# A change to a kernel

A Trainium2 kernel in Tile for eight cores. Each change is traced through the code before it is run; then its result is given, and at the end why.

## The inputs

From the reference program:

~~~python
D_MODEL = 1024
BATCH = 1
SEQ = 1024
DEPTH = 2
HEAD_DIM = 64
ROPE_THETA = 500000.0
ROT_DIM = HEAD_DIM // 4
GRID_W = 64
EPS = 1e-6
NEG_INF = -1e30
QBLK = 128
A_HEADS = 3 * D_MODEL // (4 * HEAD_DIM)
A_WIDTH = A_HEADS * HEAD_DIM
A_PATTERNS = ((128, 1), (512, 4), (2048, 16))
B_GROUP_DIM = 64
B_GROUPS = D_MODEL // (4 * B_GROUP_DIM)
B_WIDTH = B_GROUPS * B_GROUP_DIM
B_CHUNK = 128
EVEN_IN = 3 * A_WIDTH + 2 * B_WIDTH
C_HEADS = D_MODEL // (2 * HEAD_DIM)
C_Q_RANK = D_MODEL // 4
C_KV_RANK = D_MODEL // 8
C_NOPE = HEAD_DIM
C_ROPE = HEAD_DIM // 2
C_V = HEAD_DIM
D_HEADS = D_MODEL // (2 * HEAD_DIM)
D_KV_HEADS = 2
D_GROUP = D_HEADS // D_KV_HEADS
D_THETA = 10000.0
ODD_IN = C_Q_RANK + C_KV_RANK + C_ROPE + (D_HEADS + 2 * D_KV_HEADS) * HEAD_DIM
N_EXPERTS = 16
EC_FACTOR = 2
EXPERT_FF = 512
kernel_name = "hybrid_dilated_gmlp_mla_axialgqa_ecmoe_encoder"
~~~

The reference program's inputs, by name, type and shape, before any split over the cores:

~~~text
x: bfloat16 [1, 1024, 1024]
norm_mix: bfloat16 [2, 1024]
norm_ffn: bfloat16 [2, 1024]
even_w_in: bfloat16 [1, 1024, 2816]
even_gmlp_norm: bfloat16 [1, 4, 64]
even_w_spatial: bfloat16 [1, 4, 128, 128]
even_b_spatial: bfloat16 [1, 4, 128]
even_w_out: bfloat16 [1, 1024, 1024]
odd_w_in: bfloat16 [1, 1024, 1184]
odd_cq_norm: bfloat16 [1, 256]
odd_w_cq_up: bfloat16 [1, 256, 768]
odd_ckv_norm: bfloat16 [1, 128]
odd_w_ckv_up: bfloat16 [1, 128, 1024]
odd_dq_norm: bfloat16 [1, 64]
odd_dk_norm: bfloat16 [1, 64]
odd_w_out: bfloat16 [1, 1024, 1024]
moe_w_router: bfloat16 [2, 1024, 16]
moe_w_gate: bfloat16 [2, 16, 1024, 512]
moe_w_up: bfloat16 [2, 16, 1024, 512]
moe_w_down: bfloat16 [2, 16, 512, 1024]
final_norm: bfloat16 [1024]
~~~

## The kernel

This version passes the check below. Parts that the changes do not touch are left out, as marked.

~~~python
import math
import ml_dtypes
import numpy as np
import concourse.bass as bass
from concourse import mybir
from concourse.replica_groups import get_cc_xor_peer_info
F16, F32, BF = mybir.dt.float16, mybir.dt.float32, mybir.dt.bfloat16
AF, OP, AX = mybir.ActivationFunctionType, mybir.AluOpType, mybir.AxisListType
G = [list(range(8))]
DEBUG = False
DBG = []
A_ID, B2, B3 = 0.72021484375, 0.96240234375, 1.525390625
NEG = -60000.0
EPS = 1e-6
def input_shard_spec():
    e = (None, ("core_a", "core_b", "hbm"), None, None)
    return {"moe_w_gate": e, "moe_w_up": e, "moe_w_down": e}
def win(t):
    return max(0, 128 * t - 32), min(512, 128 * t + 160)
def chunk_of(r):
    return 2 * (r % 4) + r // 4
def tables():
# ... lines 23 to 34 left out
    def freq(theta, r):
        half = r // 2
        return np.power(np.float32(theta), -np.arange(half, dtype=np.float32) * np.float32(2.0 / r)).astype(np.float32)
    def cs(pos, f):
        ang = (pos.astype(np.float32)[:, None] * f[None, :]).astype(np.float32)
        return np.cos(ang).astype(np.float32), np.sin(ang).astype(np.float32)
# ... lines 41 to 59 left out
def kernel(tc, ins, outs):
    nc = tc.nc
    out = outs[0]
    V, S, T, P_, D = nc.vector, nc.scalar, nc.tensor, nc.gpsimd, nc.sync
    dbg_on = DEBUG
    def dump(name, ap):
        if dbg_on:
            h = nc.dram_tensor(name, list(ap.shape), ap.dtype)
            nc.sync.dma_start(out=h[tuple(slice(None) for _ in ap.shape)], in_=ap)
            DBG.append(name)
# ... lines 70 to 76 left out
    def coll(dst, src, **kw):
        with tc.collective(replica_groups=G, shared_outs=[dst], sems=1) as cc:
            (r,) = cc.sems
            inc = cc.remote_dma_broadcast_einops(dst, src, remote_sem=r, **kw)
            cc.wait_inc(r, inc, acquire=[dst])
    def ag(dst, src):
        coll(dst, src, repeat="R p f -> S p R f")
    def a2a(dst, src):
        coll(dst, src, rearrange="R p S f -> S p R f")
    class Exchange:
        def __init__(self, outs_):
            self.co = tc.collective(replica_groups=G, shared_outs=outs_, sems=len(outs_))
            self.cc = self.co.__enter__()
            self.sems = list(self.cc.sems)
        def send(self, dst, src, **kw):
            r = self.sems.pop(0)
            inc = self.cc.remote_dma_broadcast_einops(dst, src, remote_sem=r, **kw)
            self.cc.wait_inc(r, inc, acquire=[dst])
            if not self.sems:
                self.co.__exit__(None, None, None)
        def a2a(self, dst, src):
            self.send(dst, src, rearrange="R p S f -> S p R f")
        def ag(self, dst, src):
            self.send(dst, src, repeat="R p f -> S p R f")
    SYNC = mybir.DependencyInfo(mybir.DependencyClass.Sync, mybir.DependencyReason.DATA)
    gate = [None]
    def ld(out, in_, eng=None):
        i = (eng or D).dma_start(out=out, in_=in_)
        if gate[0] is not None:
            tc.add_manual_dep(i.ins, gate[0].ins.name, SYNC, reason="load order")
        return i
    from contextlib import ExitStack
    with ExitStack() as top:
# ... lines 110 to 112 left out
        def ps2(dt=F32):
            cnt[0] += 1
            return pp.tile([128, 1024 if dt == F32 else 2048], dt, tag="b2", bufs=2, name=f"pb{cnt[0]}")
        def ps1(dt=F32):
            cnt[0] += 1
            return pp.tile([128, 512 if dt == F32 else 1024], dt, tag="b1", bufs=4, name=f"pa{cnt[0]}")
        c16 = P0.tile([128, 4, 128], F16, name="c16t")
        c32 = P0.tile([128, 160], F32, name="c32t")
        xz = P0.tile([128, 1024], BF, name="xz")
        idb = P0.tile([128, 128], BF, name="idb")
        xres = [P0.tile([128, 1024], F32, name=f"xr{i}") for i in range(2)]
        ones16 = P0.tile([128, 8], F16, name="ones16")
        zer16 = P0.tile([128, 8], F16, name="zer16")
        gbc = P0.tile([128, 4, 1024], BF, name="gbc")
        wr = P0.tile([128, 2, 8, 16], BF, name="wr")
        wr32 = P0.tile([128, 2, 8, 16], F32, name="wr32")
        ropes = P0.tile([128, 224], F32, name="ropes")
        gT24 = P0.tile([128, 24], F32, name="gT24")
        gT = P0.tile([128, 4, 128], F16, name="gT")
        mw = top.enter_context(tc.sbuf_pool(name="mw", bufs=6))
        id16, aid, tri, iota = c16[:, 0, :], c16[:, 1, :], c16[:, 2, :], c16[:, 3, :]
        idf, mhalf, later, tokid = c32[:, 0:128], c32[:, 128:144], c32[:, 144:152], c32[:, 152:160]
        wz = P0.tile([128, 512], F16, name="wz")
        P_.memset(wz[:], 0.0)
        def warm(n):
            p = ps1()
            for i in range(n):
                T.matmul(p[:], wz[:, 0:128], wz[:], start=True, stop=True)
        def load_expert(l, e, part=slice(0, 3)):
            w3 = []
            for n, k in (("moe_w_gate", 8), ("moe_w_up", 8), ("moe_w_down", 4))[part]:
                t = mw.tile([128, k, 4096 // k], BF, tag="mw", name=f"{n}{l}{e}")
                for j in range(2):
                    a = slice(j * k // 2, (j + 1) * k // 2)
                    ld(t[:, a], ins[n][l, e].rearrange("(a p) f -> p a f", p=128)[:, a])
                w3.append(t)
            return w3
        def rsq(pool, ms, n, name, inv=1.0, ms2=None):
            e = pool.tile([128, n], F32, name=name + "e")
            r = pool.tile([128, n], F32, name=name + "r")
            if ms2 is None:
                P_.tensor_scalar(e[:], ms, inv, EPS, OP.mult, OP.add)
            else:
                P_.tensor_scalar(e[:], ms, ms2, EPS, OP.add, OP.add)
            P_.tensor_tensor(r[:], e[:], mhalf[:, 0:n], OP.pow)
            return r
        def row_rstd(pool, x, name):
            ms = pool.tile([128, 2], F32, name=name + "m")
            junk = pool.tile([128, 512], BF, name=name + "j")
            for hf in range(2):
                S.activation(junk[:], x[:, 512 * hf:512 * hf + 512], AF.Square, scale=1.0 / 32, accum_out=ms[:, hf:hf + 1])
            return rsq(pool, ms[:, 0:1], 1, name, ms2=ms[:, 1:2])
        ET = mybir.EngineType
        top.enter_context(tc.manual_schedule(engines={ET.PE, ET.Activation, ET.DVE, ET.SP, ET.Pool}))
        THIRDS = [slice(0, 512), slice(512, 768), slice(768, 1024)]
        def front(l, xin, proj, hT):
            me_ = P0.tile([128, 6], F32, name=f"rfe{l}")
            ms = me_[:, 3:6]
            pts = {}
            def tr(i):
                c = THIRDS[i]
                pts[i] = ps1()
                for a in range(c.start // 128, c.stop // 128):
                    o = a * 128 - c.start
                    T.transpose(pts[i][:, o:o + 128], xin[:, a * 128:(a + 1) * 128], idf)
                n = c.stop - c.start
                (V.tensor_copy if i == 1 else S.copy)(hT[:, c], pts[i][:, 0:n])
            def sq(i):
                c = THIRDS[i]
                S.activation(xz[:, c], xin[:, c], AF.Square, scale=1.0 / 32, accum_out=ms[:, i:i + 1])
            def route(i):
                c = THIRDS[i]
                for a in range(c.start // 128, c.stop // 128):
                    T.matmul(pl[:, 0:16], hT[:, a * 128:(a + 1) * 128], wr32[:, l, a, :], start=(a == 0), stop=(a == 7))
# ... lines 187 to 209 left out
        with ExitStack() as ph:
            R1 = ph.enter_context(tc.sbuf_pool(name="r1", bufs=1))
            krecv = R1.tile([128, 8, 384], F16, name="krecv", tag="tk")
            qrecv = R1.tile([128, 8, 384], F16, name="qrecv", tag="tq")
            vrecv = R1.tile([128, 8, 390], F16, name="vrecv", tag="tv")
            KC = ph.enter_context(tc.sbuf_pool(name="kc", bufs=1))
            Kc = KC.tile([128, 2, 3, 512], F16, name="Kc")
            K2 = KC.tile([128, 2, 3, 512], F16, name="K2")
            Qd = KC.tile([128, 3, 512], F16, name="Qd")
            Q2 = KC.tile([128, 3, 512], F16, name="Q2")
            Vc = KC.tile([128, 2, 4, 3, 130], F16, name="Vc")
            mt = KC.tile([128, 1280], F16, name="mt")
            sv = KC.tile([128, 896], F16, name="sv")
            arecv = KC.tile([128, 8, 128], F16, name="arecv")
            arecv2 = KC.tile([128, 8, 64], F16, name="arecv2")
            AT = ph.enter_context(tc.sbuf_pool(name="at", bufs=2))
            ZP = ph.enter_context(tc.sbuf_pool(name="zp", bufs=1))
            winz = ZP.tile([128, 8, 512], BF, name="winz")
            wsp = ZP.tile([128, 4, 128], BF, name="wsp")
            bsp = ZP.tile([4, 128], BF, name="bsp")
            bs16 = ZP.tile([4, 128], F16, name="bs16")
            sel = ZP.tile([4, 256], F16, name="sel")
            gn = ZP.tile([128, 256], BF, name="gn")
# ... lines 233 to 235 left out
            xq = E0.tile([128, 1024], BF, name="xq")
            D.dma_start(out=xq[:], in_=ins["x"][0].rearrange("(t i b) d -> t b i d", b=2, i=128)[bass.ds(tt_, 1), bass.ds(bb_, 1)].rearrange("t b i d -> (t b i) d"))
            D.dma_start(out=c16[:], in_=c16_h[:, :, :])
            nm8 = E0.tile([24, 128], BF, name="nm8")
# ... lines 240 to 244 left out
            for i, (o, n) in enumerate(chunks):
                if i < 6:
                    w = mw.tile([128, 8, 512], BF, tag="mw", name=f"win{i}")
# ... lines 248 to 270 left out
            def xT(x, name, pool, mid=None, eng=V):
                p = ps1(BF)
                hi = pool.tile([128, 8, 128], F16, name=name + "h")
                lo = pool.tile([128, 8, 128], F16, name=name + "l")
                f = pool.tile([128, 8, 128], F32, name=name + "f", tag="xf")
# ... lines 276 to 290 left out
            rq8 = E0.tile([128, 1], F32, name="rq8")
            P_.tensor_scalar(rq8[:], rq[:], 0.125, None, OP.mult)
            kpay = E0.tile([128, 8, 3, 128], F16, name="kpay")
            qpay = E0.tile([128, 8, 3, 128], F16, name="qpay")
            vpay = E0.tile([128, 8, 3, 130], F16, name="vpay")
# ... lines 296 to 300 left out
            def proj(w, n, hi, lo):
                p = ps1()
                for a in range(8):
                    for j, x in enumerate((hi, lo)):
                        T.matmul(p[:, 0:n], x[:, a, :], w[:, a, 0:n], start=(a == 0 and j == 0), stop=(a == 7 and j == 1))
                return p
            offs = (bb_ * 4, (1 - bb_) * 4)
            def canon(dst, src, eng=V):
                for h in range(3):
                    eng.tensor_copy(dst[:, h, :].rearrange("p (t i) -> p t i", t=4), src[:, :, 128 * h:128 * h + 128])
            hls = {}
            def post_a(ci, p):
                f = E1.tile([128, 6, 64], F32, name="pf", tag="pf")
                hls[ci] = f
                return S.activation(f[:].rearrange("p h c -> p (h c)"), p[:, 0:384], AF.Copy, scale=(rq8 if ci in (2, 3) else rq)[:])
            def post_t(ci):
                pt = ps1(F16)
                for h in range(6):
                    T.transpose(pt[:, h * 128:(h + 1) * 128], hls[ci][:, h].rearrange("p j c -> p (j c)"), id16)
                hls[ci] = pt
            def post_rope(ci):
                f = hls[ci]
                A = E1.tile([128, 6, 16], F32, name="ra", tag="ra")
                B = E1.tile([128, 6, 16], F32, name="rb", tag="rb")
                V.tensor_tensor(A[:], f[:, :, 0:16], evt[:, 0:1, :].to_broadcast([128, 6, 16]), OP.mult)
                V.tensor_tensor(B[:], f[:, :, 0:16], evt[:, 1:2, :].to_broadcast([128, 6, 16]), OP.mult)
                V.tensor_tensor(f[:, :, 0:8], A[:, :, 0:8], B[:, :, 8:16], OP.subtract)
                V.tensor_tensor(f[:, :, 8:16], A[:, :, 8:16], B[:, :, 0:8], OP.add)
            def post_copy(ci):
                half, pt = ci % 2, hls[ci]
                pay = kpay if ci < 2 else qpay
                src = pt[:, 0:768].rearrange("p (g f) -> p g f", g=2)
                for b in range(2):
                    dst = pay[:, 4 * b + 2 * half:4 * b + 2 * half + 2].rearrange("p g h f -> p g (h f)")
                    i_ = (V.tensor_copy if b else S.copy)(dst, src)
                return i_
            def post_hl(ci):
                f = hls[ci]
                hl = E1.tile([128, 6, 2, 64], F16, name="hl", tag="hl")
                S.copy(hl[:, :, 0, :], f[:])
                V.tensor_tensor(hl[:, :, 1, :], f[:], hl[:, :, 0, :], OP.subtract)
                hls[ci] = hl
            def post_v(ci):
                half = ci % 2
                fg = hls[ci][:].rearrange("p (g h) c -> p g h c", g=2)
                for g in range(2):
                    s = 2 * half + g
                    S.copy(vpay[:, s, :, 0:64], fg[:, g])
                    V.tensor_tensor(vpay[:, s, :, 66:130], fg[:, g], vpay[:, s, :, 0:64], OP.subtract)
                sl = slice(2 * half, 2 * half + 2)
                V.tensor_copy(vpay[:, 4 + 2 * half:6 + 2 * half].rearrange("p s h f -> p (s h f)"), vpay[:, sl].rearrange("p s h f -> p (s h f)"))
# ... lines 352 to 354 left out
            def p5():
                nxt.append(proj(wch[5], 384, xqh, xql))
# ... lines 357 to 388 left out
            def pz_part(i):
                for a in (2 * i, 2 * i + 1):
                    for j, x in enumerate((xzh, xzl)):
                        T.matmul(pz[:, 0:512], x[:, a, :], winz[:, a, :], start=(a == 0 and j == 0), stop=(a == 7 and j == 1))
# ... lines 393 to 404 left out
            def load_wo():
                ld(WO[:, 8:10, :], wo[768:1024, :].rearrange("(a p) f -> p a f", p=128))
                wo4 = wo[0:768, :].rearrange("(g r) f -> r g f", r=192)
                ld(WO[:, 0:4, :], wo4[0:128])
                for j in range(2):
                    ld(WO[64 * j:64 * j + 64, 4:8, :], wo4[128:192])
                ld(gbc[:, 0, :], ins["norm_ffn"][0].partition_broadcast(128))
            ahl = R1.tile([128, 4, 6, 64], F16, name="ahl", tag="tk")
            avn = R1.tile([128, 4, 3, 128], F16, name="avn", tag="tq")
            apay = KC.tile([128, 8, 2, 64], F16, name="apay")
            apay2 = KC.tile([128, 8, 64], F16, name="apay2")
            mcs = {}
            def tsame(t):
                return slice(384 - 128 * t, 896 - 128 * t)
            def toth(t, base):
                a, z = win(t)
                o = base + a - (128 * t - 32)
                return slice(o, o + z - a)
            def max_tile(h, t):
                if t == 0:
                    mcs[h] = AT.tile([128, 8], F32, name="mc", tag="mc")
# ... lines 426 to 431 left out
                jk = AT.tile([128, 512], BF, name="jk", tag="jk", bufs=1)
# ... lines 433 to 435 left out
            def max_row(h):
                mn = AT.tile([128, 4], F16, name="mn", tag="mn")
                mx = AT.tile([128, 4], F32, name="mx", tag="mx")
                V.tensor_tensor(mx[:], mcs[h][:, 0:4], mcs[h][:, 4:8], OP.max)
                V.tensor_scalar(mn[:], mx[:], -1.0, None, OP.mult)
                pr = ps1()
                for t in range(4):
                    T.matmul(pr[64:65, 128 * t:128 * t + 128], mn[:, t:t + 1], id16, start=True, stop=True)
                S.copy(Q2[64:65, h, :], pr[64:65, 0:512])
            Pst = {}
            def exp_tile(h, t):
                a, zz = win(t)
                w = zz - a
                p = ps2()
                ks = slice(128 * t, 128 * t + 128)
                for j, (qs, o, n, ms) in enumerate(((slice(0, 512), 0, 512, tsame(t)), (slice(a, zz), 512, w, toth(t, 896)))):
                    T.matmul(p[:, o:o + n], Kc[:, j, h, ks], Qd[:, h, qs], start=True, stop=False)
                    T.matmul(p[:, o:o + n], aid, mt[:, ms], start=False, stop=False)
                    T.matmul(p[:, o:o + n], K2[:, j, h, ks], Q2[:, h, qs], start=False, stop=True)
                pe = AT.tile([128, 704], F16, name=f"pe{t}", tag=f"pe{t}")
                Pst[h, t] = pe
                return S.activation(pe[:, 0:512 + w], p[:, 0:512 + w], AF.Exp)
            def pv(h):
# ... lines 459 to 476 left out
                rc = AT.tile([128, 4], F32, name="rc", tag="rc")
                af = AT.tile([128, 4, 64], F32, name="af", tag="af")
                vl = AT.tile([128, 4, 64], F32, name="vl", tag="vl", bufs=1)
# ... lines 480 to 489 left out
            z, z2, ze = (ZP.tile([128, 512], F32, name=n) for n in ("z", "z2", "ze"))
            vsq, go = (ZP.tile([128, 256], F32, name=n) for n in ("vsq", "go"))
            vhl, ghl = (ZP.tile([128, 2, 256], F16, name=n) for n in ("vhl", "ghl"))
            vms = ZP.tile([128, 4], F32, name="vms")
            wspT = ZP.tile([128, 4, 128], BF, name="wspT")
            st = {}
            def g0():
                S.activation(z[:], pz[:, 0:512], AF.Copy, scale=rz[:])
                P_.tensor_tensor(z2[:], z[:], z[:], OP.mult)
            def g1():
                V.tensor_scalar(z2[:], z2[:], 0.044715, 1.0, OP.mult, OP.add)
                P_.tensor_tensor(z2[:], z2[:], z[:], OP.mult)
            def g2():
                S.activation(z2[:], z2[:], AF.Tanh, scale=0.7978845608028654)
            def g3():
                V.scalar_tensor_tensor(z2[:], z2[:], 1.0, z[:], OP.add, OP.mult)
                V.tensor_scalar(ze[:], z2[:], 0.5, None, OP.mult)
                P_.tensor_tensor(vsq[:], ze[:, 256:512], ze[:, 256:512], OP.mult)
            def g4():
                V.tensor_reduce(vms[:], vsq[:].rearrange("p (g c) -> p g c", g=4), AX.X, OP.add)
                st["vr"] = rsq(ZP, vms[:], 4, "vr", 1.0 / 64)
                pw = ps1(BF)
                for g in range(4):
                    T.transpose(pw[:, g * 128:(g + 1) * 128], wsp[:, g], idb[:])
                S.copy(wspT[:], pw[:, 0:512].rearrange("p (g q) -> p g q", g=4))
            def g5():
                v4 = "p (g c) -> p g c"
                V.tensor_copy(bs16[:], bsp[:])
                V.tensor_tensor(vsq[:].rearrange(v4, g=4), ze[:, 256:512].rearrange(v4, g=4), st["vr"][:].unsqueeze(2).to_broadcast([128, 4, 64]), OP.mult)
                V.tensor_tensor(vsq[:], vsq[:], gn[:], OP.mult)
                S.copy(vhl[:, 0], vsq[:])
            def g6():
                V.tensor_tensor(vhl[:, 1], vsq[:], vhl[:, 0], OP.subtract)
            def g7():
                pm = ps1()
                for g in range(4):
                    c = slice(64 * g, 64 * g + 64)
                    T.matmul(pm[:, c], bs16[:], sel[:, c], start=True, stop=False)
                    T.matmul(pm[:, c], wspT[:, g], vhl[:, 0, c], start=False, stop=False)
                    T.matmul(pm[:, c], wspT[:, g], vhl[:, 1, c], start=False, stop=True)
                V.tensor_tensor(go[:], pm[:, 0:256], ze[:, 0:256], OP.mult)
                S.copy(ghl[:, 0], go[:])
            def g8():
                V.tensor_tensor(ghl[:, 1], go[:], ghl[:, 0], OP.subtract)
            def g9():
                pgt = ps1(F16)
                gflat = ghl[:].rearrange("p j c -> p (j c)")
                for j in range(4):
                    T.transpose(pgt[:, j * 128:(j + 1) * 128], gflat[:, j * 128:(j + 1) * 128], id16)
                V.tensor_copy(gT[:], pgt[:, 0:512].rearrange("p (g q) -> p g q", g=4))
            steps = [g0, g1, g2, g3, g4, g5, g6, g7, g8, g9]
            def a_out(ks_, pay, recv):
                for tp in range(2):
# ... lines 543 to 548 left out
                    for t, p in ps:
                        for b in range(2):
                            src = p[:, 0:128 * len(ks_)].rearrange("p (k b j) -> p k b j", k=len(ks_), b=2)[:, :, b, :]
                            (V.tensor_copy if b else S.copy)(pay[:, 4 * b + t].rearrange("p (k j) -> p k j", k=len(ks_)), src)
                exa.a2a(recv[:], pay)
            for t in range(4):
# ... lines 555 to 559 left out
            for h in range(3):
                for t in range(4):
                    g_ = exp_tile(h, t)
                    if (h, t) == (0, 0):
# ... lines 564 to 567 left out
                        WP = ph.enter_context(tc.sbuf_pool(name="wp", bufs=1, reuse_waits="tile"))
                        WO = WP.tile([128, 10, 1024], BF, name="WO")
# ... lines 570 to 578 left out
                    if todo:
                        max_tile(*todo.pop(0))
                    if h < 2 and t == 3:
                        max_row(h + 1)
                    if h == 0 and t == 3:
                        for j in range(2):
                            V.tensor_copy(Vc[:, j].rearrange("p t h c -> p t (h c)"), vrecv[:, bass.ds(offs[j], 4), :])
                    if steps and (h, t) not in ((0, 0), (0, 2)):
                        steps.pop(0)()
                    if h > 0 and t == 1:
                        pv(h - 1)
                    if h == 2 and t == 3:
                        a_out((0, 1), apay[:].rearrange("p s k f -> p s (k f)"), arecv)
            av = arecv[:].rearrange("p (b g) (k j) -> p g k j b", b=2, k=2)
# ... lines 593 to 595 left out
            pv(2)
            px = [ps1(), ps2(), ps2()]
            for i, c in enumerate(THIRDS):
                for j in range(4):
                    T.matmul(px[i][:, 0:c.stop - c.start], gT[:, j, :], WO[:, 8 + j % 2, c], start=(j == 0), stop=False, skip_group_check=True)
            def av_mm(i):
                c = THIRDS[i]
                for g in range(4):
                    for k in range(2):
                        T.matmul(px[i][:, 0:c.stop - c.start], avn[:, g, k], WO[:, g, c], start=False, stop=False, skip_group_check=True)
            a_out((2,), apay2[:], arecv2)
            av_mm(0)
            for hf in range(2):
                (V.tensor_copy if hf else S.copy)(avn[:, 2 * hf:2 * hf + 2, 2].rearrange("p g (j b) -> p g j b", b=2), av2[:, 2 * hf:2 * hf + 2])
            for i in (1, 2):
                av_mm(i)
            def even_out(i):
                c = THIRDS[i]
                n = c.stop - c.start
                for g in range(4):
                    T.matmul(px[i][:, 0:n], avn[:, g, 2], WO[:, 4 + g, c], start=False, stop=(g == 3), skip_group_check=True)
                V.tensor_tensor(xres[0][:, c], px[i][:, 0:n], xz[:, c], OP.add)
            fr0 = front(0, xres[0], even_out, WP.tile([128, 1024], F32, name="hT"))
            dump("d_x1", xres[0][:])
        OW = top.enter_context(tc.sbuf_pool(name="ow", bufs=1, reuse_waits="tile"))
        owin = OW.tile([128, 8, 1184], BF, name="owin")
        wcq = OW.tile([128, 2, 768], BF, name="wcq")
        wckv = OW.tile([128, 1024], BF, name="wckv")
        gcq = OW.tile([128, 384], BF, name="gcq")
        gdr = OW.tile([128, 128], BF, name="gdr")
        gd = OW.tile([128, 10, 64], F16, name="gd")
        gdc = OW.tile([128, 10, 64], F16, name="gdc")
        gds = OW.tile([128, 10, 64], F16, name="gds")
        WO1 = OW.tile([128, 8, 1024], BF, name="WO1")
        oh16 = OW.tile([128, 1024], F16, name="oh16")
        ohT = OW.tile([128, 8, 128], F16, name="ohT")
        payd = OW.tile([128, 8, 322], F16, name="payd")
        payc = OW.tile([128, 8, 322], F16, name="payc")
        trieps = OW.tile([128, 128], F32, name="trieps")
        P_.tensor_scalar(trieps[:], tri, 1.2e-38, None, OP.mult)
        qms = OW.tile([128, 4], F32, name="qms")
        qjk = OW.tile([128, 256], BF, name="qjk")
        oct_ = ropes[:, 32:96].rearrange("p (j f) -> p j f", j=2)
        odt = ropes[:, 96:224].rearrange("p (j f) -> p j f", j=2)
        def load_odd(ws):
# ... lines 641 to 649 left out
            for X, K in ((payd, 64), (payc, 96)):
                P_.memset(X[K:128, :, 0:256], 0.0)
                P_.memset(X[K:K + 1, :, 128:256], 1.0)
                P_.memset(X[:, :, 320:322], 1.0)
            P_.tensor_scalar(gd[:, 0:8, :], gdr[:, 0:64].unsqueeze(1).to_broadcast([128, 8, 64]), 0.125, None, OP.mult)
            P_.tensor_copy(gd[:, 8:10, :], gdr[:, 64:128].unsqueeze(1).to_broadcast([128, 2, 64]))
            P_.tensor_tensor(gdc[:], gd[:], odt[:, 0:1, :].to_broadcast([128, 10, 64]), OP.mult)
            P_.tensor_tensor(gds[:], gd[:], odt[:, 1:2, :].to_broadcast([128, 10, 64]), OP.mult)
        hd = [nc.dram_tensor(f"hd{l}", [1024, 1024], F16) for l in range(2)]
        def moe(l, xin, xout, ws, gi, before, after_ag, quarter, fr):
            with ExitStack() as ph:
                M = ph.enter_context(tc.sbuf_pool(name=f"m{l}", bufs=1, reuse_waits="tile"))
                M2 = ph.enter_context(tc.sbuf_pool(name=f"n{l}", bufs=2, reuse_waits="tile"))
                affR = M.tile([128, 8, 2], F32, name="affR")
                b16 = M.tile([128, 8, 1024], F16, name="b16", tag="b16")
                ex_ = Exchange([affR[:], b16[:, :, 0:512], b16[:, :, 512:1024]])
                pl, r = fr
                lm = M.tile([128, 1], F32, name="lm")
                lm2 = M.tile([128, 1], F32, name="lm2")
                V.tensor_reduce(lm[:], pl[:, 0:16], AX.X, OP.max, negate=True)
                V.tensor_tensor(lm2[:], lm[:], r[:], OP.mult)
                ex = M.tile([128, 16], F32, name="ex")
                es = M.tile([128, 1], F32, name="es")
                S.activation(ex[:], pl[:, 0:16], AF.Exp, bias=lm2[:], scale=r[:], accum_out=es[:])
                er = M.tile([128, 1], F32, name="er")
                V.reciprocal(er[:], es[:])
                aff = M.tile([128, 8, 2], F32, name="aff")
                V.tensor_scalar(aff[:].rearrange("p s e -> p (s e)"), ex[:], er[:], None, OP.mult)
                ex_.a2a(affR[:], aff[:])
                h16 = M.tile([128, 1024], F16, name="h16")
                for hf in range(2):
# ... lines 681 to 683 left out
                for hf in range(2):
                    c = slice(512 * hf, 512 * hf + 512)
                    D.dma_start(out=hd[l][:, c].rearrange("(r p) f -> p r f", p=128), in_=b16[:, :, c])
                warm(4)
                affh = M.tile([128, 8, 2, 3], F16, name="affh")
                for e in range(2):
                    P_.tensor_copy(affh[:, :, e, 2], tokid)
                P_.tensor_copy(affh[:, :, :, 0], affR[:])
                P_.tensor_tensor(affh[:, :, :, 1], affR[:], affh[:, :, :, 0], OP.subtract)
                Pm = M.tile([128, 8, 256], F16, name="Pm")
                rank = M.tile([128, 2, 8], F32, name="rank")
                xsT = M.tile([128, 2, 8, 128], F16, name="xsT")
                PT = M.tile([128, 2, 1024], F16, name="PT")
                gate_ = M.tile([128, 2], F32, name="gate")
                y16 = M.tile([128, 2, 1024], F16, name="y16")
                rows = [M.tile([128, 1024], F32, name=f"row{e}", tag=f"row{e}") for e in range(2)]
                eqs, Gs, pks = {}, {}, {}
                slot = sorted(range(8), key=chunk_of)
                def bcast(e):
                    prs = []
                    for hf in range(2):
                        pr = ps1()
                        for w in range(4):
                            T.transpose(pr[:, w * 128:(w + 1) * 128], affR[:, slot[4 * hf + w], e:e + 1].to_broadcast([128, 128]), idf)
                        prs.append(pr)
                    return prs
                def row_copy(e, prs):
                    for hf in range(2):
                        S.copy(rows[e][:, 512 * hf:512 * hf + 512], prs[hf][:])
                prs0 = bcast(0)
                row_copy(0, prs0)
                accs = [M.tile([128, 8], F32, name=f"acc{e}") for e in range(2)]
                def cmp_tile(e, w):
                    row, R = rows[e], slot[w]
                    col = affR[:, R, e:e + 1]
                    Gm = M2.tile([128, 1024], F16, name="Gm", tag="Gm", bufs=8)
                    i_ = V.scalar_tensor_tensor(Gm[:, 0:128], row[:, 128 * w:128 * w + 128], col, trieps[:], OP.subtract, OP.is_lt)
                    if w < 7:
                        n = 896 - 128 * w
                        V.tensor_scalar(Gm[:, 128:128 + n], row[:, 128 * w + 128:1024], col, None, OP.is_le)
                        S.activation(PT[:, e, 0:n], Gm[:, 128:128 + n], AF.Copy, accum_out=accs[e][:, R:R + 1])
                    else:
                        P_.memset(accs[e][:, R:R + 1], 0.0)
                    Gs[e, w] = Gm
                    return i_
                def rank_mm(e, w):
                    if w == 0:
                        pks[e] = ps1()
                        T.matmul(pks[e][:, 0:8], id16, zer16[:], start=True, stop=False, skip_group_check=True)
                    for w2 in range(w, 8):
                        T.matmul(pks[e][:, slot[w2]:slot[w2] + 1], Gs[e, w][:, 128 * (w2 - w):128 * (w2 - w) + 128], ones16[:, 0:1], start=False, stop=(w == 7), skip_group_check=True)
                def onehot(e):
                    lt = M2.tile([128, 8], F32, name="lt", tag="lt")
                    V.tensor_tensor(lt[:], later, accs[e][:], OP.subtract)
                    V.tensor_tensor(rank[:, e, :], pks[e][:, 0:8], lt[:], OP.add)
                    for R in range(8):
                        V.tensor_scalar(Pm[:, R, e * 128:(e + 1) * 128], iota, rank[:, e, R:R + 1], None, OP.is_equal)
                def gather(e, qs=(0, 1)):
                    g = None
                    for q in qs:
                        p = ps1()
                        for a in range(4):
                            for R in range(8):
                                T.matmul(p[:, a * 128:(a + 1) * 128], b16[:, R, (4 * q + a) * 128:(4 * q + a + 1) * 128], Pm[:, R, e * 128:(e + 1) * 128], start=(R == 0), stop=(R == 7))
                        g = S.copy(xsT[:, e, 4 * q:4 * q + 4, :].rearrange("p a s -> p (a s)"), p[:])
                    return g
                def gates(e):
                    pg = ps1()
                    for R in range(8):
                        T.matmul(pg[:, 0:3], Pm[:, R, e * 128:(e + 1) * 128], affh[:, R, e, :], start=(R == 0), stop=(R == 7))
                    return pg
                def gates2(e, pg):
                    gs = M2.tile([128, 2], F32, name="gs", tag="gs")
                    V.tensor_scalar(gs[:], pg[:, 0:2], 0.5, None, OP.mult)
                    V.tensor_tensor(gate_[:, e:e + 1], gs[:, 0:1], gs[:, 1:2], OP.add)
                def fetch(e, pg):
                    ix = M2.tile([128, 1], mybir.dt.uint32, name="ix", tag="ix")
                    V.tensor_copy(ix[:], pg[:, 2:3])
                    return P_.indirect_dma_start(PT[:, e, :], None, hd[l][:, :], bass.IndirectOffsetOnAxis(ap=ix[:, 0:1], axis=0))
                def spread(e):
                    p = ps1(F16)
                    for a in range(8):
                        T.transpose(p[:, a * 128:(a + 1) * 128], PT[:, e, a * 128:(a + 1) * 128], id16)
                    for hf in range(2):
                        (V.tensor_copy if hf else S.copy)(xsT[:, e, 4 * hf:4 * hf + 4].rearrange("p a s -> p (a s)"), p[:, 512 * hf:512 * hf + 512])
                def ptr(e):
                    p = ps1(F16)
                    for R in range(8):
                        T.transpose(p[:, R * 128:(R + 1) * 128], Pm[:, R, e * 128:(e + 1) * 128], id16)
                    return p
                def ffn_mm(e, q, mid=None, at=(1, 1)):
                    p = ps1()
                    for j, w in enumerate(ws[e][0:2]):
                        for f in range(2):
                            if mid is not None and (j, f) == at:
                                mid()
                            for a in range(8):
                                T.matmul(p[:, 256 * j + f * 128:256 * j + (f + 1) * 128], w[:, a, (2 * q + f) * 128:(2 * q + f + 1) * 128], xsT[:, e, a, :], start=(a == 0), stop=(a == 7))
                    return p
                def ffn_act(e, q, p):
                    th = M2.tile([128, 256], F32, name="th", tag="th")
                    S.activation(th[:], p[:, 0:256], AF.Tanh, scale=0.5)
                    V.scalar_tensor_tensor(th[:], th[:], 1.0, p[:, 0:256], OP.add, OP.mult)
                    tT = M2.tile([128, 2, 128], F16, name="tT", tag=f"tT{q}")
                    V.tensor_tensor(tT[:].rearrange("p f s -> p (f s)"), th[:], p[:, 256:512], OP.mult)
                    return tT
                def down(e, tTs):
                    for hf in range(2):
                        c = slice(512 * hf, 512 * hf + 512)
                        py = ps1()
                        for q in range(2):
                            for f in range(2):
                                T.matmul(py[:], tTs[q][:, f, :], ws[e][2][:, 2 * q + f, c], start=(q == 0 and f == 0), stop=(q == 1 and f == 1), skip_group_check=True)
                        if hf:
                            V.tensor_scalar(y16[:, e, c], py[:], gate_[:, e:e + 1], None, OP.mult)
                        else:
                            S.activation(y16[:, e, c], py[:], AF.Copy, scale=gate_[:, e:e + 1])
                for w in range(8):
                    g = cmp_tile(0, w)
                    rank_mm(0, w)
                    if w < 7:
                        warm(1)
                gate[0] = g
                before(ws)
                onehot(0)
                row_copy(1, bcast(1))
# ... lines 810 to 815 left out
                def ranks1():
                    for w in range(8):
                        rank_mm(1, w)
                def issue1():
                    pg = gates(1)
                    gate[0] = fetch(1, pg)
                    after_ag(ws)
                    gates2(1, pg)
# ... lines 824 to 829 left out
                pp0 = ptr(0)
                V.tensor_copy(PT[:, 0, :], pp0[:])
                spread(1)
                f0 = ffn_mm(1, 0)
# ... lines 834 to 836 left out
                pp1 = ptr(1)
                S.copy(PT[:, 1, :], pp1[:])
                down(1, (t0, t1))
                prcv = M.tile([128, 8, 1024], F16, name="prcv", tag="b16")
                ex_ = Exchange([prcv[:, :, 256 * q:256 * q + 256] for q in range(4)])
                for q in range(4):
                    c = slice(256 * q, 256 * q + 256)
                    part = M.tile([128, 8, 256], F16, name=f"part{q}", tag=(f"row{q}" if q < 2 else f"part{q}"))
                    for R in range(0, 8, 2):
                        p = ps1()
                        for j in range(2):
                            for e in range(2):
                                T.matmul(p[:, 256 * j:256 * j + 256], PT[:, e, (R + j) * 128:(R + j + 1) * 128], y16[:, e, c], start=(e == 0), stop=(e == 1))
                        (V.tensor_copy if R % 4 else S.copy)(part[:, R:R + 2, :].rearrange("p a f -> p (a f)"), p[:])
                    ex_.a2a(prcv[:, :, c], part[:])
                cq_ = [slice(256 * q, 256 * q + 256) for q in range(4)]
                qsteps = [quarter(q, cq_[q], xout) for q in range(4)]
                def qsum(i):
                    c = cq_[i]
                    p = ps1()
                    for R in range(8):
                        T.matmul(p[:, 0:256], id16, prcv[:, R, c], start=(R == 0), stop=(R == 7))
                    gate[0] = V.tensor_tensor(xout[:, c], p[:, 0:256], xin[:, c], OP.add)
                    next(qsteps[i], None)
                    S.activation(qjk[:], xout[:, c], AF.Square, scale=1.0 / 32, accum_out=qms[:, i:i + 1])
                def qnext(i):
                    next(qsteps[i], None)
# ... lines 864 to 876 left out
        OP_ = {}
        def odd_quarter(q, c, x2):
            if q == 0:
                OP_["d"], OP_["c"] = ps2(), ps2()
            pd, pc = OP_["d"], OP_["c"]
            V.tensor_tensor(oh16[:, c], x2[:, c], gbc[:, 1, c], OP.mult)
            yield
            p = ps1(F16)
            for a in (2 * q, 2 * q + 1):
                T.transpose(p[:, (a % 2) * 128:(a % 2 + 1) * 128], oh16[:, a * 128:(a + 1) * 128], id16)
            S.copy(ohT[:, 2 * q:2 * q + 2], p[:, 0:256].rearrange("p (a i) -> p a i", a=2))
            yield
            for a in (2 * q, 2 * q + 1):
                for o, n, d0 in ((416, 512, 0), (928, 256, 512)):
                    T.matmul(pd[:, d0:d0 + n], ohT[:, a, :], owin[:, a, o:o + n], start=(a == 0), stop=(a == 7), skip_group_check=True)
                T.matmul(pc[:, 0:416], ohT[:, a, :], owin[:, a, 0:416], start=(a == 0), stop=(a == 7), skip_group_check=True)
        def q_rstd(pool, name):
            m = pool.tile([128, 1], F32, name=name + "s")
            V.tensor_reduce(m[:], qms[:], AX.X, OP.add)
            return rsq(pool, m[:], 1, name)
        def load_e1(ws):
            ws[1] = load_expert(0, 1, slice(0, 2))
        moe(0, xres[0], xres[1], mw0, 0, load_e1, load_odd, odd_quarter, fr0)
        with ExitStack() as ph:
            O = ph.enter_context(tc.sbuf_pool(name="o0", bufs=1, reuse_waits="tile"))
            O2 = ph.enter_context(tc.sbuf_pool(name="o2", bufs=2, reuse_waits="tile"))
            x2 = xres[1]
            recd = O.tile([128, 8, 322], F16, name="recd")
            recc = O.tile([128, 8, 322], F16, name="recc")
# ... lines 906 to 908 left out
            r2 = O.tile([128, 1], F32, name="r2")
# ... lines 910 to 916 left out
            dA = O.tile([128, 10, 64], F32, name="dA")
            dB = O.tile([128, 10, 64], F32, name="dB")
            dsq = O.tile([128, 10, 64], F32, name="dsq")
            dms = O.tile([128, 10], F32, name="dms")
            de = O.tile([128, 10], F32, name="de")
            dr = O.tile([128, 10], F32, name="dr")
            dd = O.tile([128, 10, 64], F16, name="dd")
            cn = O.tile([128, 384], F16, name="cn")
            cms = O.tile([128, 2], F32, name="cms")
            jk = O.tile([128, 256], BF, name="ojk")
            kr = O.tile([128, 1, 32], F32, name="kr")
            ce = O.tile([128, 2], F32, name="ce")
            cr = O.tile([128, 2], F32, name="cr")
            cq96 = O.tile([128, 1], F32, name="cq96")
            cT = O.tile([128, 3, 128], F16, name="cT")
# ... lines 932 to 935 left out
            for a in range(3):
                T.transpose(p[:, a * 128:(a + 1) * 128], cn[:, a * 128:(a + 1) * 128], id16)
            V.tensor_reduce(dms[:], dsq[:], AX.X, OP.add)
            P_.tensor_scalar(de[:], dms[:], r2[:], EPS, OP.mult, OP.add)
            P_.tensor_tensor(dr[:], de[:], mhalf[:, 0:10], OP.pow)
            P_.tensor_scalar(dr[:], dr[:], r[:], None, OP.mult)
            S.copy(cT[:], p[:, 0:384].rearrange("p (a i) -> p a i", a=3))
            S.activation(jk[:], pc[:, 0:256], AF.Square, scale=1.0 / 16, accum_out=cms[:, 0:1])
            S.activation(jk[:, 0:128], pc[:, 256:384], AF.Square, scale=1.0 / math.sqrt(128.0), accum_out=cms[:, 1:2])
            V.tensor_tensor(dA[:], d3, gdc[:], OP.mult)
            V.tensor_tensor(dB[:], d3, gds[:], OP.mult)
            S.activation(kr[:, 0, :], pc[:, 384:416], AF.Copy, scale=r[:])
            for kv in range(2):
                S.activation(payd[:, 4 * kv:4 * kv + 4, 256:320], pd[:, 640 + 64 * kv:704 + 64 * kv].unsqueeze(1).to_broadcast([128, 4, 64]), AF.Copy, scale=r[:])
# ... lines 950 to 978 left out
            qs = O.tile([128, 8, 96], F32, name="qs")
            qc = O.tile([128, 8, 96], F16, name="qc")
            kc = O.tile([128, 8, 96], F16, name="kc")
            A = O.tile([128, 9, 32], F32, name="oA")
            B = O.tile([128, 9, 32], F32, name="oB")
# ... lines 984 to 996 left out
            def c_payload():
                for j, src in ((1, kc), (0, qc)):
                    p = ps1(F16)
                    for h in range(8):
                        T.transpose(p[0:96, h * 128:(h + 1) * 128], src[:, h, :], id16)
                    S.copy(payc[0:96, :, 128 * j:128 * j + 128], p[0:96, :].rearrange("p (h i) -> p h i", h=8))
                exo.a2a(recc[:], payc[:])
            oo = O.tile([128, 8, 2, 64], F16, name="oo")
            recs, Ks = (recd, recc), (64, 96)
            PPs = [O.tile([128, 8, 1024], F16, name=f"oP{j}") for j in range(2)]
            mns = [O.tile([128, 8], F16, name=f"omn{j}") for j in range(2)]
            def omax(j, R):
                rec, K = recs[j], Ks[j]
                p = ps2()
                for hf in range(2):
                    T.matmul(p[:, 512 * hf:512 * hf + 512], rec[:, R, 0:128], rec[:, 4 * hf:4 * hf + 4, 128:256], start=True, stop=True)
                return V.tensor_reduce(mns[j][:, R:R + 1], p[:], AX.X, OP.max, negate=True)
            def orow(j, hf):
                rec, K = recs[j], Ks[j]
                pr = ps1()
                for t in range(4):
                    T.matmul(pr[K:K + 1, 128 * t:128 * t + 128], mns[j][:, 4 * hf + t:4 * hf + t + 1], id16, start=True, stop=True)
                S.copy(rec[K:K + 1, 4 * hf:4 * hf + 4, 0:128], pr[K:K + 1, :].rearrange("p (t i) -> p t i", t=4))
            def oexp(j, hf, k):
                rec = recs[j]
                p = ps1()
                T.matmul(p[:], rec[:, k, 128:256], rec[:, 4 * hf:4 * hf + 4, 0:128], start=True, stop=True)
                return S.activation(PPs[j][:, k, 512 * hf:512 * hf + 512], p[:], AF.Exp)
            def opv(j, hf):
                rec = recs[j]
                rc = O2.tile([128, 4], F32, name="orc", tag="orc")
                po = ps1()
                for R in range(4 * hf, 4 * hf + 4):
                    o = (R % 4) * 65
                    for k in range(8):
                        T.matmul(po[:, o:o + 65], PPs[j][:, k, R * 128:(R + 1) * 128], rec[:, k, 256:321], start=(k == 0), stop=(k == 7))
                pov = po[:, 0:260].rearrange("p (t c) -> p t c", t=4)
                V.reciprocal(rc[:].unsqueeze(2), pov[:, :, 64:65])
                V.tensor_tensor(oo[:, 4 * hf:4 * hf + 4, 1 - j, :], pov[:, :, 0:64], rc[:].unsqueeze(2).to_broadcast([128, 4, 64]), OP.mult)
            pay2 = O.tile([128, 8, 128], F16, name="pay2")
            def o_pay(hf):
                p = ps1(F16)
                for R in range(4):
                    T.transpose(p[:, R * 128:(R + 1) * 128], oo[:, 4 * hf + R].rearrange("p j c -> p (j c)"), id16)
                if hf:
                    V.tensor_copy(pay2[:, 4:8], p[:, 0:512].rearrange("p (a i) -> p a i", a=4))
                else:
                    S.copy(pay2[:, 0:4], p[:, 0:512].rearrange("p (a i) -> p a i", a=4))
# ... lines 1045 to 1072 left out
            rec2 = O.tile([128, 8, 128], F16, name="rec2")
# ... lines 1074 to 1076 left out
            def odd_out(i):
                c = THIRDS[i]
                n = c.stop - c.start
                for R in range(8):
                    T.matmul(px[i][:, 0:n], rec2[:, R, :], WO1[:, R, c], start=(R == 0), stop=(R == 7))
                V.tensor_tensor(xres[0][:, c], px[i][:, 0:n], x2[:, c], OP.add)
            fr1 = front(1, xres[0], odd_out, O.tile([128, 1024], F32, name="hT"))
# ... lines 1084 to 1086 left out
        fo = Fp.tile([128, 1024], BF, name="fo")
        fall = Fp.tile([128, 8, 1024], BF, name="fall")
# ... lines 1089 to 1111 left out
~~~

## The check

Each version is built for the chip and then run in the instruction-level simulator with its race detector on. The run must end, and the outputs must be finite and agree with the reference within bounds. A version can fail by a data race, a semaphore race, a deadlock, NaN or inf, wrong values, a read of memory that it has not written, or a refusal by the build. The simulator fills memory that was never written with NaN and refuses most reads of bytes that still belong to an earlier tile. Tile gives a tile its slot at its first write; tiles of one tag take their slots in the order in which the code first writes them, while other ready work may be reordered; a deadlock over slots is found when the kernel is built. The race detector takes semaphore waits and drains, with what follows from them, as order. Queue order serves between TensorE's matmuls and transposes, except in the row-tile case below; on another engine it does not order a compute instruction's write after an earlier compute instruction's read, whatever the distance. It also counts as data races, when nothing orders them, two engines on one PSUM bank and 32-partition quadrant, reads included; two matmuls from different row tiles of one tiling mode into one bank and quadrant; and two Pool instructions in which different Q7 cores both read or both write the same 16 partitions, the cores being counted from each operand's start partition. A wait on an engine's compute instruction covers its earlier compute instructions. Most reads of SBUF or PSUM bytes last written under another tensor's name are refused, padding included.

## Change 1, to the kernel above

~~~diff
--- before.py
+++ after.py
@@ -686,10 +686,6 @@
                     D.dma_start(out=hd[l][:, c].rearrange("(r p) f -> p r f", p=128), in_=b16[:, :, c])
                 warm(4)
                 affh = M.tile([128, 8, 2, 3], F16, name="affh")
-                for e in range(2):
-                    P_.tensor_copy(affh[:, :, e, 2], tokid)
-                P_.tensor_copy(affh[:, :, :, 0], affR[:])
-                P_.tensor_tensor(affh[:, :, :, 1], affR[:], affh[:, :, :, 0], OP.subtract)
                 Pm = M.tile([128, 8, 256], F16, name="Pm")
                 rank = M.tile([128, 2, 8], F32, name="rank")
                 xsT = M.tile([128, 2, 8, 128], F16, name="xsT")
@@ -710,6 +706,11 @@
                 def row_copy(e, prs):
                     for hf in range(2):
                         S.copy(rows[e][:, 512 * hf:512 * hf + 512], prs[hf][:])
+                def split_aff():
+                    for e in range(2):
+                        P_.tensor_copy(affh[:, :, e, 2], tokid)
+                    P_.tensor_copy(affh[:, :, :, 0], affR[:])
+                    P_.tensor_tensor(affh[:, :, :, 1], affR[:], affh[:, :, :, 0], OP.subtract)
                 prs0 = bcast(0)
                 row_copy(0, prs0)
                 accs = [M.tile([128, 8], F32, name=f"acc{e}") for e in range(2)]
@@ -717,11 +718,15 @@
                     row, R = rows[e], slot[w]
                     col = affR[:, R, e:e + 1]
                     Gm = M2.tile([128, 1024], F16, name="Gm", tag="Gm", bufs=8)
-                    i_ = V.scalar_tensor_tensor(Gm[:, 0:128], row[:, 128 * w:128 * w + 128], col, trieps[:], OP.subtract, OP.is_lt)
+                    i_ = P_.scalar_tensor_tensor(Gm[:, 0:128], row[:, 128 * w:128 * w + 128], col, trieps[:], OP.subtract, OP.is_lt)
                     if w < 7:
                         n = 896 - 128 * w
-                        V.tensor_scalar(Gm[:, 128:128 + n], row[:, 128 * w + 128:1024], col, None, OP.is_le)
-                        S.activation(PT[:, e, 0:n], Gm[:, 128:128 + n], AF.Copy, accum_out=accs[e][:, R:R + 1])
+                        rect = row[:, 128 * w + 128:1024]
+                        if w < 4:
+                            V.tensor_scalar(Gm[:, 128:128 + n], rect, col, None, OP.is_le)
+                            S.activation(PT[:, e, 0:n], Gm[:, 128:128 + n], AF.Copy, accum_out=accs[e][:, R:R + 1])
+                        else:
+                            V.tensor_scalar(Gm[:, 128:128 + n], rect, col, 0.0, OP.is_le, OP.add, accum_out=accs[e][:, R:R + 1])
                     else:
                         P_.memset(accs[e][:, R:R + 1], 0.0)
                     Gs[e, w] = Gm
@@ -803,6 +808,7 @@
                     rank_mm(0, w)
                     if w < 7:
                         warm(1)
+                split_aff()
                 gate[0] = g
                 before(ws)
                 onehot(0)
~~~

### Trace

1. Hunks in order.
 - Hunk 1 removes four Pool instructions that fill `affh`.
 - Hunk 2 puts the same four into `split_aff()`, touching `affh`, `affR` and `tokid`.
 - Hunk 3, first line: the 128-column diagonal compare into `Gm[:, 0:128]` goes from `V` to `P_`, reading `row`, `col` and `trieps`.
 - Hunk 3, rest: for w = 4, 5, 6 the ScalarE count into `accs[e]`, with its scratch output in `PT[:, e, 0:n]`, becomes an `accum_out` of the VectorE compare. Tag `Gm` keeps `bufs=8`.
 - Hunk 4 calls `split_aff()` after the e = 0 loop. The returned `g`, stored in `gate[0]`, is now a Pool instruction.

2. Moved `affh`: does any reader come before its new writer? The only printed reader outside the moved fill is `T.matmul(pg[:, 0:3], Pm[...], affh[:, R, e, :], ...)` in `gates`. It also needs `Pm`, which `onehot` writes, and the first `onehot(0)` comes after `split_aff()`. All three last-axis columns are still written: 2 from `tokid`, 0 from the copy, 1 from the subtract. The subtract reads column 0 just written by Pool, with partition start 0 on both sides, so each Q7 core reads its own partitions and Tile records the read-after-write. `affR` has its own name in a `bufs=1` pool and is not rewritten in the printed lines. The definition of `split_aff` closes this.

3. The diagonal compare, by numbers.
 - At w = 0 Pool writes `Gm[:, 0:128]`, and V writes `Gm[:, 128:1024]` since n = 896.
 - At w = 4, n = 384: Pool writes 0:128 and V writes 128:512.
 - At w = 7 Pool alone writes 0:128.
 - `rank_mm(e, w)` reads up to column 128*(7-w)+128 = 1024-128w, exactly the written end. No unwritten column is read.

4. Is each new Pool operand legal?
 - `rows[e]`, `affR`, `trieps` and `Gm` are all SBUF tiles. None is PSUM, which the Trainium skill's GPSIMD page forbids to that engine.
 - `col` is a [128, 1] fp32 pointer scalar. Pool already takes such scalars in `P_.tensor_scalar(de[:], dms[:], r2[:], ...)`.
 - Does Pool accept the two-operator form with `is_lt`? The Trainium skill does not say: its engine page names `tensor_tensor`, `tensor_copy` and `memset`, but neither grants nor refuses this one. Printed uses of `scalar_tensor_tensor` are all on `V`. This stays an open risk of refusal, not a finding.

5. Does the value survive the engine change? `(row - col) < trieps`, with `trieps` 0 or 1.2e-38, which lies above the smallest fp32 normal of about 1.175e-38. Equal affinities give 0 < 1.2e-38 where `tri` is one and 0 < 0 elsewhere. Nothing exceeds plain fp32 arithmetic, so the tie rule is the same.

6. Slot reuse with two first writers. Tiles (0, 0..7) take all eight `Gm` slots, so (1, 0) reuses the slot of (0, 0). Could V write `Gm[:, 128:]` of (1, 0) while PE or ScalarE still reads the old tile, now that Pool makes the first write?
 - V reads `rows[1]`, written by `row_copy(1, bcast(1))`.
 - That ScalarE copy waits for transposes that PE issues after `rank_mm(0, 7)`, and a wait on an engine's compute instruction covers its earlier compute instructions.
 - ScalarE's reads of (0, 0..3) also precede that copy on its queue.
 - So V's write follows every old reader through the `rows[1]` wait. Pool reads `rows[1]` too and is covered by the same chain.

 The calls to `cmp_tile(1, w)` are in lines left out, but any call depends on `rows[1]`.

7. Could the slots deadlock? Pool issues the e = 0 compares, the memset at w = 7, then `split_aff`. Pool's compare (1, w) needs the release of an e = 0 tile, whose last readers are the PE matmuls and, for (0, 0..3), the ScalarE count, all earlier in code and dependent only on earlier writes. Nothing in the e = 0 chain waits for `split_aff`. Dependencies run forward only.

8. The count on VectorE. `V.tensor_scalar(Gm..., rect, col, 0.0, OP.is_le, OP.add, accum_out=...)` writes 0/1 into fp16, unchanged, and sums with add into fp32 `accs`. Whether 0.0 acts as an addend or a seed, the total is the count, at most 384. The accumulator is fp32, so low precision does not arise. The skill's PSUM page knows `tensor_scalar` with an accumulator output. The innermost free axis is plain 2-D, and there is only one tensor input, so the two-input quadrant hazard does not apply.

9. `accs[e]` coverage: w = 0..3 by ScalarE, 4..6 by V, 7 by `P_.memset`. `slot` is a permutation of 0..7, so eight distinct columns are written. `onehot` reads all eight on V; the V accumulator writes need a same-engine wait, which Tile emits for a tracked read-after-write, and the ScalarE and Pool columns get cross-engine waits.

10. Lost `PT` writes for w ≥ 4: was that data used? They were scratch. `PT[:, 1, :]` is fully written by `fetch`, and `PT[:, 0, :]` by `V.tensor_copy(PT[:, 0, :], pp0[:])`. The w = 0 scratch at 0:896 remains, and later writers have tracked waits after it.

11. `gate[0] = g`: `ld` adds a Sync dependency from the Pool compare (0, 7) to each load. `issue1` already sets the gate to a Pool DMA and `qsum` to a V instruction, so the edge accepts instructions of either engine; this one is a compute instruction ahead of the loads. It delays loads only, and the `mw` slots have their own waits.

12. Pool against Pool. `trieps` is written by Pool from partition 0 and read by Pool from partition 0, as are `rows`, `affR`, `Gm` and `affh`. Among these operands every core keeps its own 16 partitions, so no cross-core pair appears among them.

13. Weighing. No race, slot cycle, unread byte or value change was found. The riskiest new access is the split `Gm` tile written by Pool and V; `row_copy(1, bcast(1))` closes its reuse. What remains is a possible build refusal of the Pool two-operator compare, which nothing printed decides. The forecast is that the version passes, with refusal as the main alternative.

Verdict before the run: it passes the check (chance of passing: 68 in 100).

### Result

The version was refused by the build.

~~~text
ValueError: I-1167: Engine Pool is invalid for TensorScalarPtr instruction. Must be DVE. A scalar_tensor_tensor runs only on the Vector engine (DVE), and the compiler refuses the program. Use nc.vector.scalar_tensor_tensor
~~~

## Trying a fix

The message says that engine Pool is invalid for a TensorScalarPtr instruction, which is what `scalar_tensor_tensor` becomes, and that only DVE may run it. Hunk 3 sets this off: in `cmp_tile`, `i_ = V.scalar_tensor_tensor(Gm[:, 0:128], ...)` became `P_.scalar_tensor_tensor(...)`. The first call, `cmp_tile(0, 0)`, already has the illegal form, so no operand, width or order of events matters. Step 4 of the trace raised the question but left it open. The repair has to give this subtract-then-`is_lt` form an engine that accepts it. Putting that one call back on `V` keeps its arithmetic and needs no scratch tile, while a Pool split into two instructions would rest on a Pool `is_lt` that nothing printed shows. The late `split_aff()` and the VectorE counts stay. The other printed `scalar_tensor_tensor` calls, in `g3` and `ffn_act`, are on `V`.

~~~diff
--- before.py
+++ after.py
@@ -719,5 +719,5 @@
                     col = affR[:, R, e:e + 1]
                     Gm = M2.tile([128, 1024], F16, name="Gm", tag="Gm", bufs=8)
-                    i_ = P_.scalar_tensor_tensor(Gm[:, 0:128], row[:, 128 * w:128 * w + 128], col, trieps[:], OP.subtract, OP.is_lt)
+                    i_ = V.scalar_tensor_tensor(Gm[:, 0:128], row[:, 128 * w:128 * w + 128], col, trieps[:], OP.subtract, OP.is_lt)
                     if w < 7:
                         n = 896 - 128 * w
~~~

The compare returns to the form that passed in the first kernel, and `gate[0]` again holds a VectorE instruction. `V` alone writes `Gm`, all within partitions starting at 0, and no tile or byte is added. What the refusal may have hidden is the new `accum_out` with `OP.add` and 0.0 for w = 4 to 6, whose counts of at most 384 are exact, and the later `affh` fill, still before `gates`. Both look sound, so a pass is likely. Chance of passing: 86 in 100.

The patched version passed the check.

The run confirms that the refusal came from the engine of this one call, and that the deferred `split_aff()` and the VectorE counts for w = 4 to 6 pass together with the restored line, though not on a chip. The patch cures the fault and adds no order. It gives up the part of the change that moved the diagonal compare to Pool. Neither remaining part was tested alone. No other printed call needs mending.

## Why change 1 failed

The deciding rule comes from the build: support belongs to the instruction together with its engine, and the fused form with a scalar operand and a second tensor is legal on VectorE alone. Legal SBUF operands and correct waits cannot make up for that. Before the change every printed use of this form was on `V`, and that alone protected these lines.

On a chip. The build refuses this version, so no program exists and nothing reaches a chip.

The trace in hindsight. Step 4 was the place. It asked whether Pool accepts the two-operator form, observed that the printed uses of `scalar_tensor_tensor` are all on `V`, then left the matter as "an open risk of refusal, not a finding". Step 13 ranked it only as the main alternative to a pass. The supporting point, `P_.tensor_scalar(de[:], dms[:], r2[:], ...)`, shows that Pool takes a pointer scalar in `tensor_scalar`; it shows nothing about an instruction that adds a second tensor.

The printed code leaned the other way: Pool has `tensor_scalar`, `tensor_tensor`, `tensor_copy`, `memset` and the indirect DMA, while the fused form stands on `V` in `g3`, `ffn_act` and, before the change, `cmp_tile`. That usage was evidence, though not proof.

The failing version was never built, so its own result tests none of the data-flow steps. Steps 2, 8, 9 and 10, on the moved `affh`, the VectorE counts and the `PT` scratch, carry over to the patched version, whose pass agrees with them. What steps 6, 7 and 12 say of a Pool compare remains untested. Step 12 also reads as if Pool wrote `rows` and `affR`: `row_copy` writes `rows` on ScalarE and the exchange fills `affR`, so Pool only reads them. This had no part in the refusal.

To carry over. When a change moves an instruction to another engine, check that engine's support for that exact operation before its data flow. Pool's acceptance of `tensor_scalar` with a pointer scalar does not extend to `scalar_tensor_tensor`.
